# A change to a kernel

A Trainium2 kernel in raw Bass. Each change is traced through the code before it is run; then its result is given, and at the end why.

## The inputs

From the reference program:

~~~python
D_MODEL = 1024
BATCH = 1
SEQ = 512
DEPTH = 2
ROPE_THETA = 10000.0
QBLOCK = 128
NORM_EPS = 1e-6
NEG_INF = -1e30
MLA_HEADS = 8
MLA_Q_LORA = 384
MLA_KV_LORA = 256
MLA_NOPE = 64
MLA_ROPE = 32
MLA_V = 64
SWA_HEADS = 8
SWA_KV_HEADS = 2
SWA_HD = 64
SWA_WINDOW = 128
DIFF_HEADS = 4
DIFF_HD = 64
FOX_HEADS = 8
FOX_HD = 64
FORGET_BIAS_MEAN = 3.0
EVEN_WIDTH = MLA_HEADS * MLA_V + SWA_HEADS * SWA_HD
ODD_WIDTH = DIFF_HEADS * 2 * DIFF_HD + FOX_HEADS * FOX_HD
EVEN_SPLITS = [MLA_Q_LORA, MLA_KV_LORA, MLA_ROPE, SWA_HEADS * SWA_HD,
               SWA_KV_HEADS * SWA_HD, SWA_KV_HEADS * SWA_HD, EVEN_WIDTH]
ODD_SPLITS = [DIFF_HEADS * 2 * DIFF_HD, DIFF_HEADS * 2 * DIFF_HD, DIFF_HEADS * 2 * DIFF_HD,
              FOX_HEADS * FOX_HD, FOX_HEADS * FOX_HD, FOX_HEADS * FOX_HD, FOX_HEADS, ODD_WIDTH]
EVEN_IN = sum(EVEN_SPLITS)
ODD_IN = sum(ODD_SPLITS)
N_MIXERS = 2
CONV_WIDTH = 31
HGRN_HEADS = 8
HGRN_DK = D_MODEL // HGRN_HEADS
CHUNK = 64
D_FF = 4 * D_MODEL
def setup_inputs(seed=0):
    out = dict(first_inputs(seed))
    for name, value in second_inputs(seed + 1).items():
        if name != "x":
            out[name + "_2"] = value
    return out
def setup_inputs(seed=0):
    import zlib
    import numpy as np
    out = dict(_drawn_inputs(seed))
    spreads = {}
    factors = {'b_ada': 2.865,
     'g_pre': 4.902,
     'g_post': 6.233,
     'ev_q_norm': 8.0,
     'ev_kv_norm': 8.0,
     'ev_sinks': 8.0,
     'od_subln': 34.402,
     'norm1_g_2': 4.009,
     'ada_b_2': 2.728,
     'conv_dw_b_2': 21.962,
     'conv_ln_g_2': 5.139,
     'conv_ln_b_2': 43.147,
     'hgrn_lb_logits_2': 8.0,
     'hgrn_gn_g_2': 6.204,
     'norm2_g_2': 4.842}
    for name, (base, spread) in spreads.items():
        noise = np.random.default_rng([zlib.crc32(name.encode()), seed]).standard_normal(out[name].shape)
        drawn = base * np.exp(spread * noise) if base else spread * noise
        out[name] = __import__('jax').numpy.asarray(drawn.astype(out[name].dtype))
    for name, factor in factors.items():
        out[name] = (out[name] * factor).astype(out[name].dtype)
    return out
~~~

## The kernel

This version passes the check below. Parts that the changes do not touch are left out, as marked.

~~~python
import numpy as np
import concourse.bass as bass
from concourse import mybir
from contextlib import ExitStack
F32, F32R, BF16, U8 = mybir.dt.float32, mybir.dt.float32r, mybir.dt.bfloat16, mybir.dt.uint8
ALU, ACT, AX = mybir.AluOpType, mybir.ActivationFunctionType, mybir.AxisListType
P, S, D = 128, 512, 1024
C = D // P
NT = S // P
RING = 4
RAW_RING = 3
# ... lines 12 to 18 stand in the diff
TAPS = 31
# ... lines 20 to 22 left out
    at, where = 0, {}
# ... lines 24 to 27 left out
VECTORS, NV = columns([
# ... lines 29 to 32 left out
TABLES, NTAB = columns([("ident", P), ("ones", P), ("perm64", P), ("perm96", P), ("causal", P),
# ... lines 34 to 38 left out
        at, n = TABLES[name]
# ... lines 40 to 53 left out
    for name, dim, rows in (("64", 64, np.arange(P)), ("96", 32, np.arange(64, 96))):
# ... lines 55 to 80 left out
        at, n = VECTORS[name]
# ... lines 82 to 99 left out
def weight_tiles(I):
# ... lines 101 to 107 left out
    for rows in (slice(512, 1024), slice(0, 512)):
# ... lines 109 to 128 left out
    for n, t in enumerate(out):
# ... lines 130 to 136 stand in the diff
    return np.ascontiguousarray(np.broadcast_to(np.stack([I["c"][0], I["c_2"][0]])[None], (P, 2, D)))
N_TILES = 20 + 16 + 16 + 33 + 8 + 24 + 64 + 48 + 64
N_ADA = 144
PARTITION_END = 229344
class Signal:
    def __init__(self, sem):
        self.sem, self.total = sem, 0
    def take(self, n):
        m = Mark(self.sem, self.total)
        self.total += n
        return m
class Mark:
    def __init__(self, sem, base):
        self.sem, self.base = sem, base
    def at(self, k, less=0):
        return k + (self.base - less)
def build(nc, x_in, vec_in, tab_in, mask_in, w_in, ada_in, cond_in, out, upto=99):
    ctx = ExitStack()
    with ctx:
        sems = {}
        free_places = {"a_split": 2, "glu": 2}
        def signal(name):
            if name not in sems:
                sems[name] = Signal(ctx.enter_context(nc.semaphore(name)))
                sems[name].total = free_places.get(name, 0)
            return sems[name]
        def sb(name, shape, dt=F32):
            return ctx.enter_context(nc.sbuf_tensor(name, shape, dt))
        XT = sb("xT", [P, C, S])
        hh_at = (nc.sbuf_base + 31) // 32 * 32
        hl_at = hh_at + 4 * C * S
        HH, HL = sb("h_hi", [P, C, S], F32R), sb("h_lo", [P, C, S], F32R)
        assert nc.sbuf_base == hl_at + 4 * C * S
        RAW = sb("w_raw", [P, RAW_RING, D])
        WH, WL = sb("w_hi", [P, RING, D], F32R), sb("w_lo", [P, RING, D], F32R)
        ADA = sb("ada_raw", [P, ADA_RING, D])
        VEC, TAB = sb("vectors", [P, NV]), sb("tables", [P, NTAB])
        MASKS = sb("level_masks", [P, 2, len(LEVELS), P], U8)
        MOD, MODRAW = sb("mod", [P, N_ADA]), sb("mod_sums", [P, N_ADA])
        COND = sb("cond", [P, D])
        GAIN = sb("gains", [P, 64])
# ... lines 178 to 183 left out
        def view(kb, shape, size=None):
            n = int(np.prod(shape))
            a = AR[:, int(kb * 256):int(kb * 256) + n]
            if len(shape) == 1:
                return a
            names = "abcd"[:len(shape)]
            return a.rearrange(f"p ({' '.join(names)}) -> p {' '.join(names)}", **{names[i]: shape[i] for i in range(len(shape))})
        def place_at(name, offset, shape, dt=F32):
            return nc.alloc_sbuf_tensor_at(name, shape, dt, offset=offset)
        bank = [ctx.enter_context(nc.psum_tensor(f"bank{i}", [P, S], F32)) for i in range(8)]
        def vec(name, i=0, n=1):
            at, _ = VECTORS[name]
            return VEC[:, at + i:at + i + n]
        def tab(name, rows=slice(0, P), c0=0, n=None):
# ... lines 198 to 201 left out
        arrived = [ctx.enter_context(nc.semaphore(f"w_arrived{i}")) for i in range(RAW_RING)]
# ... lines 203 to 208 stand in the diff
        w_lo_ready = ctx.enter_context(nc.semaphore("w_lo_ready"))
        tile_done = ctx.enter_context(nc.semaphore("tile_done"))
        ada_summed = ctx.enter_context(nc.semaphore("ada_summed"))
        out_sent = ctx.enter_context(nc.semaphore("out_sent"))
        class Own:
            def __init__(self, name):
                self.sem, self.n = ctx.enter_context(nc.semaphore(name)), 0
# ... lines 216 to 219 left out
        def split_hi(eng, n):
            slot, raw, w = n % RING, n % RAW_RING, tile_width[n]
            eng.wait_ge(arrived[raw], 16 * (n // RAW_RING) + 16)
            eng.wait_ge(tile_done, n + 1)
            nc.scalar.activation(WH[:, slot, 0:w], RAW[:, raw, 0:w], ACT.Copy).then_inc(w_hi_ready, 1)
# ... lines 225 to 231 stand in the diff
        tile_width = []
        bank_read = {}
        def free_bank(pe, mark):
            if mark:
                pe.wait_ge(*mark)
        ada_given = [ADA_FIRST]
        def ada_next(tiles):
            places = {}
            for t in tiles:
                if ada_given[0] < N_ADA:
                    places[t] = (ada_given[0],)
                    ada_given[0] += 1
            return places
        class Stage:
# ... lines 246 to 248 left out
            def dve(self, e): pass
            def pool(self, e): pass
            def pe_step(self, e, i): self.pe(e)
            def act_step(self, e, i): self.act(e)
# ... lines 253 to 260 stand in the diff
                next_tile[0] += count
                tile_width.extend([K * M] * count)
                if isinstance(chunks, Mark):
                    chunks = [after(chunks, k) for k in range(K)]
# ... lines 265 to 271 left out
            def matmuls(self, t, ks):
                slot, o = (self.n0 + t) % RING, bank[self.banks[t]][0:self.M, :]
                for k in ks:
                    cols = slice(k * self.M, (k + 1) * self.M)
                    nc.tensor.matmul(o, WH[:, slot, cols], self.hi(k), start=(k == 0), stop=False)
# ... lines 277 to 289 stand in the diff
                for k in range(p * self.K // self.parts, (p + 1) * self.K // self.parts):
                    if self.chunks and t == 0 and self.chunks[k]:
                        pe.wait_ge(self.chunks[k].sem, self.chunks[k].at(1))
                    last = self.matmuls(t, (k,))
                if p == self.parts - 1:
                    last.then_inc(tile_done, 1)
            def evacuate(self, eng, t):
# ... lines 297 to 303 stand in the diff
                    if self.parts == 1:
                        self.evacuate(act, t)
# ... lines 306 to 312 stand in the diff
                    t = t - 1 if p == 1 or t == self.count else -1
# ... lines 314 to 321 left out
        class Interleaved(Project):
            def pe_part(self, pe, t, part):
                n = self.n0 + t
                if part == 0:
                    pe.wait_ge(w_lo_ready, n + 1 + RING)
                    free_bank(pe, self.before[t])
                last = self.matmuls(t, range(part * self.K // 4, (part + 1) * self.K // 4))
                if part == 3:
                    last.then_inc(tile_done, 1)
# ... lines 331 to 336 left out
        def plain_evac(dst, at, func=ACT.Copy, rows=slice(0, P)):
            place = dst if callable(dst) else lambda k: dst[:, k, :]
            def evac(eng, b, t, j, half, free):
                nc.scalar.activation(place(t + at)[rows, :], b[rows, :], func).then_inc(free.sem, 1)
# ... lines 341 to 358 stand in the diff
            slot = place % ADA_RING
            if a == 48:
                dve.wait_ge(cond_ready.sem, cond_ready.at(2))
            dve.wait_ge(ada_arrived[slot], 16 * (place // ADA_RING + 1))
            nc.vector.tensor_tensor_reduce(ADA[:, slot, :], ADA[:, slot, :], COND[:], 1.0, 0.0, ALU.mult, ALU.add,
                                           MODRAW[:, a:a + 1]).then_inc(ada_summed, 1)
        class ModBias(Stage):
            def __init__(self, first, end):
                self.first, self.end, self.read = first, end, signal("mod_ready").take(1)
            def dve(self, dve):
                dve.wait_ge(ada_summed, self.end)
                n = self.end - self.first
                nc.vector.tensor_tensor(MOD[:, self.first:self.end], MODRAW[:, self.first:self.end], vec("b_ada0", self.first, n), ALU.add).then_inc(self.read.sem, 1)
                dve.wait_ge(self.read.sem, self.read.at(1))
        def norm_scratch(kb):
            return view(kb, (2, S)), view(kb + 4, (2, S)), view(kb + 8, (2, S)), view(kb + 12, (S,)), view(kb + 14, (S,))
        class Norm(Stage):
# ... lines 376 to 437 left out
            def dve_step(self, dve, i):
# ... lines 439 to 472 left out
                if k >= 1:
# ... lines 474 to 476 left out
                    if self.func or not self.bias:
                        h = self.h if self.func else self.t
                        nc.vector.tensor_tensor(lo, h[:, j % 2, :], hi.bitcast(F32), ALU.subtract).then_inc(self.split.sem, 1)
                    else:
                        nc.vector.scalar_tensor_tensor(lo, self.t[:, j % 2, :], self.bias(j), hi.bitcast(F32), ALU.add, ALU.subtract).then_inc(self.split.sem, 1)
        schedule = []
        def run(s):
            for i in range(s.steps):
# ... lines 485 to 492 stand in the diff
                if self._act: self._act(e)
            def dve(self, e):
                if self._dve: self._dve(e)
        cond_ready = signal("cond_ready").take(2)
        consts_ready = signal("consts_ready").take(4)
# ... lines 498 to 520 stand in the diff
        class Tokens(Stage):
            def __init__(self, items, ready=(), banks=(6, 7)):
# ... lines 523 to 585 left out
            def __init__(self, items, on="pool"):
                self.items, self.on, self.steps = items, on, len(items)
                self.copied = signal("keys_copied_" + on).take(len(items))
# ... lines 589 to 757 left out
            def __init__(self, place):
                self.place = place
            def take(self, dve, g, read):
                nc.vector.tensor_copy(self.place(g), bank[7][:]).then_inc(read.sem, 1)
        class Gated:
            def __init__(self, n, gates, tmp, hi, lo, gated):
                self.gates, self.tmp, self.hi, self.lo, self.gated = gates, tmp, hi, lo, gated
                self.done = signal("out_split").take(n)
            def take(self, dve, g, read):
                dve.wait_ge(self.gated.sem, self.gated.at(g + 1))
                if g:
                    dve.wait_ge(self.done.sem, self.done.at(g))
                nc.vector.scalar_tensor_tensor(self.tmp[:], bank[7][:], 0.5, self.gates(g), ALU.mult, ALU.mult).then_inc(read.sem, 1)
                dve.wait_ge(read.sem, read.at(g + 1))
# ... lines 772 to 775 left out
        def weave(*tracks):
            order = []
            for n, (stage, start, every, *span) in enumerate(tracks):
                first, end = span or (0, stage.steps)
                order += [(start + every * (i - first), n, i, stage) for i in range(first, end)]
            for _, _, i, stage in sorted(order, key=lambda o: o[:3]):
                schedule.append((stage, i))
        def gate_gain(l):
            ready = signal("gains").take(1)
            def dve(d):
                nc.vector.tensor_tensor(GAIN[:, 8:16], MOD[:, 24 * l + 16:24 * l + 24], vec("g_post", 8 * l, 8), ALU.mult).then_inc(ready.sem, 1)
                d.wait_ge(ready.sem, ready.at(1))
# ... lines 788 to 791 left out
            def dve(d):
                nc.vector.scalar_tensor_tensor(GAIN[:, 0:8], MOD[:, at + 8:at + 16], 1.0, vec("g_pre", 8 * l, 8), ALU.add, ALU.mult).then_inc(ready.sem, 1)
                d.wait_ge(ready.sem, ready.at(1))
# ... lines 795 to 797 left out
        class GateProject(Project):
            def __init__(self, count, K, M, hi, lo, place, **more):
                self.place, self.turned_on = place, signal("gate_tanh").take(count)
                Project.__init__(self, count, K, M, hi, lo, [], self.times, evac_engine="dve", **more)
            def times(self, dve, b, t, j, half, free):
                dve.wait_ge(self.turned_on.sem, self.turned_on.at(t + 1))
                nc.vector.scalar_tensor_tensor(self.place(t), self.place(t), 1.0, b[:], ALU.add, ALU.mult).then_inc(free.sem, 1)
            def act_step(self, act, i):
                Project.act_step(self, act, i)
                t, p = i // self.parts, i % self.parts
                if t and (p == 1 or t == self.count):
# ... lines 809 to 821 stand in the diff
                      ready=[(after(a1.free, 3), 2)], sums=7)
            tv = Tokens([(Z[:, SV, :], 0, P, VS, after(a1.free, SV))], banks=(6,))
            whole = slice(0, P)
# ... lines 825 to 831 stand in the diff
            swa_out = Gated(4, lambda g: G[:, 4 + g, :], tmp, lambda g: SH[:, g, :], lambda g: SL[:, g, :], gates.free)
            swa = Attention([([(Z[64 * (h % 2):64 * (h % 2) + 64, SQ + h // 2, :], Z[64 * (h % 2):64 * (h % 2) + 64, SV - h // 4, :])],
# ... lines 834 to 840 stand in the diff
            low = slice(64, 96)
            r1 = Rope([(Z[low, KR, :], low, None)] + [(Q[low, h, :], low, after(pq.free, h)) for h in range(8)], "perm96", "cos96", "sin96",
# ... lines 843 to 849 left out
            mla_out = Gated(4, lambda g: G[:, g, :], tmp, lambda g: HH[:, g, :], lambda g: HL[:, g, :], after(gates.free, 4))
            mla = Attention([([(Q[0:96, h, :], KV[0:96, h, :])], (lambda j, h=h: VM[:, j, h, :])) for h in range(8)], 96.0 ** -0.5,
                            mla_out, E, PT, ready=[(swa_out.done, 4)], made={h: (after(r1.roped, h + 1), after(spread.copied, h)) for h in range(8)})
# ... lines 853 to 861 stand in the diff
            return (np0.t_ready, C)
        xready = even_layer()
        class HeadNorm(Stage):
            def __init__(self, items, gates, hi, lo, scale, sq, tmp, sums, ready, gated, free):
# ... lines 866 to 924 left out
        class Split(Stage):
            def __init__(self, src, n, hi, lo, ready):
                self.src, self.n, self.hi, self.lo, self.ready = src, n, hi, lo, ready
                self.high, self.split = signal("o_hi").take(n), signal("o_split").take(n)
# ... lines 929 to 933 left out
            def dve(self, dve):
                for k in range(self.n):
                    dve.wait_ge(self.high.sem, self.high.at(k + 1))
                    nc.vector.tensor_tensor(self.lo[:, k, :], self.src[:, k, :], self.hi[:, k, :].bitcast(F32), ALU.subtract).then_inc(self.split.sem, 1)
        final, final_src = xready, XT[:]
        lam_init = 0.8 - 0.6 * float(np.exp(-0.3))
        def odd_layer(xready):
            mod_gain(1)
            n1 = run(Norm(XT, C, lambda k: GAIN[:, k:k + 1], lambda k: MOD[:, 24 + k:25 + k], HH, HL, 0, ready=[xready]))
# ... lines 943 to 949 stand in the diff
            u, mn, NF, products = Z[0:8, FF, :], view(4, (S,))[0:8, :], view(82, (S,))[0:8, :], view(6, (2, 64))
# ... lines 951 to 958 left out
                step(1, nc.vector.tensor_scalar(u, u, vec("forget")[0:8, :], None, ALU.add))
# ... lines 960 to 971 left out
            def forget_act(a):
# ... lines 973 to 976 left out
                a.wait_ge(fg.sem, fg.at(6))
# ... lines 978 to 984 stand in the diff
                             ready=[(fg, 11), (r1.roped, 8), (tv.copied, 4)], lam=lamcol, dv=P)
            a2 = Project(12, C, P, HH, HL, [], plain_evac(Z, FQ), ada=ada_next(range(12)), banks=(0, 1, 2), parts=4)
# ... lines 987 to 995 left out
                            made={2 * g: (after(a2.free, g), after(a2.free, 4 + g), after(tf.copied, g)) for g in range(4)})
# ... lines 997 to 1002 stand in the diff
            ol = lambda k: HL[:, k, :] if k < 4 else FL[:, k - 4, :]
            yp = run(Project(8, C, P, oh, ol, [(hn.split, 4)], plain_evac(Y, 0), chunks=[None] * 4 + [after(fox_out.done, k) for k in range(4)], ada=ada_next(range(8))))
# ... lines 1005 to 1018 stand in the diff
                g = MOD[:, bass.ds(t + gate_at, 1)]
                nc.vector.scalar_tensor_tensor(x, b[:], g, x, ALU.mult, ALU.add).then_inc(free.sem, 1)
# ... lines 1021 to 1026 stand in the diff
                squared, a_hi, a_split = signal("a_squared").take(8), signal("a_hi").take(8), signal("a_split").take(8)
                relued = signal("relued").take(8)
                def evac(eng, b, t, j, half, free, squared=squared, a_split=a_split, relued=relued):
                    eng.wait_ge(a_split.sem, a_split.at(t, less=1))
                    nc.scalar.activation(R2[:, j % 2, :], b[:], ACT.Relu).then_inc(free.sem, 1)
                    eng.wait_ge(free.sem, free.at(t, less=-1))
                    nc.scalar.activation(A2[:, j % 2, :], R2[:, j % 2, :], ACT.Square).then_inc(squared.sem, 1)
                def work(eng, t, j, half, squared=squared, a_hi=a_hi, a_split=a_split):
                    eng.wait_ge(squared.sem, squared.at(t, less=-1))
                    nc.vector.tensor_copy(AH[:, bass.ds(t, 1), :].rearrange("p a s -> p (a s)"), A2[:, j % 2, :]).then_inc(a_hi.sem, 1)
# ... lines 1037 to 1052 stand in the diff
            padded = signal("u_padded").take(2)
# ... lines 1054 to 1066 left out
            def conv_work(eng, t, j, half):
# ... lines 1068 to 1074 left out
                eng.wait_ge(glu.sem, glu.at(c, less=-1))
                at, _ = VECTORS["dw_w"]
                bat, _ = VECTORS["dw_b"]
                nc.vector.tensor_scalar(y, u[:, 0:S], VEC[:, bass.ds(c * TAPS + at, 1)], VEC[:, bass.ds(c + bat, 1)], ALU.mult, ALU.add).then_inc(taps.sem, 1)
                for tap in range(1, TAPS):
# ... lines 1080 to 1089 stand in the diff
                self.h, self.buf, self.projected, self.woven = h, buf, projected, woven
                self.gated, self.mixed, self.logged = signal("gate_sigmoid").take(2), signal("gate_mixed").take(2), signal("gate_logged").take(2)
                self.kmul = signal("k_scaled").take(2)
            def act(self, act):
                B, K, Q, GF = (self.buf[k] for k in "B K Q GF".split())
# ... lines 1095 to 1114 left out
                    nc.vector.tensor_scalar(self.buf["K"][:, d, :], self.buf["K"][:, d, :], om, None, ALU.mult).then_inc(self.kmul.sem, 1)
# ... lines 1116 to 1120 left out
            def __init__(self, head, SQ, R, T):
                self.head, self.SQ, self.R, self.T = head, SQ, R, T
                self.squared, self.summed, self.rooted, self.applied = (signal(k).take(1) for k in ("o_squared", "o_square_summed", "o_square_read", "o_applied"))
                self.scaled = signal("o_rstd").take(1)
# ... lines 1125 to 1139 left out
        class HgrnHead(Stage):
# ... lines 1141 to 1222 left out
            def dve(self, dve):
                def order3(a, c):
                    return a.rearrange("p (b c) -> p b c", c=c)
                for d in range(2):
                    B = self.B[:, d, :]
# ... lines 1228 to 1292 left out
        def lower_bounds():
# ... lines 1294 to 1316 left out
                nc.scalar.activation(STAT[:, 64:80], STAT[:, 64:80], ACT.Exp).then_inc(s2.sem, 1)
# ... lines 1318 to 1324 stand in the diff
                          E2=view(43, (S,)), AX=view(45, (6 * P,)), VT=view(48, (NT, P)), OS=view(50, (S,)), ET=STAT[:, 90:94])
            T, SQ, R = view(52, (S,)), view(54, (S,)), view(56, (S,))
            OH = view(60, (8, S))
            def head_buffers(h):
                at = 14 * (h % 2)
                return dict(shared, Q=view(at, (S,)), K=view(at + 2, (2, S)), B=view(at + 6, (2, S)), VF=view(at + 10, (S,)), GF=view(at + 12, (S,)))
            def head_evac(buf):
                places = [buf["Q"], buf["B"][:, 0, :], buf["B"][:, 1, :], buf["VF"], buf["GF"]]
# ... lines 1333 to 1339 stand in the diff
                gates = run(Gates(h, buf, pj.free, woven))
# ... lines 1341 to 1347 left out
                tv = run(Tokens([(buf["VF"], 0, P, buf["VT"], None)], ready=ready, banks=(6,)))
                woven = Interleaved(5, C, P, HH, HL, [], head_evac(head_buffers(h + 1))) if h < 7 else None
                head = run(HgrnHead(h, buf, gates, tv, last_norm, woven))
                pj = woven
            run(Do(dve=head.add_directions))
            norm = run(HgrnNorm(head, SQ, R, T))
# ... lines 1354 to 1360 stand in the diff
        if upto >= 3:
# ... lines 1362 to 1374 left out
        @block.sync
        def _(sp):
            def weight(n):
                raw = n % RAW_RING
                sp.wait_ge(w_lo_ready, RING + 1 + n - RAW_RING)
                sp.dma_start(RAW[:, raw, 0:tile_width[n]], w_in[n, :, 0:tile_width[n]]).then_inc(arrived[raw], 16)
            def modulation(a):
                place = a - ADA_FIRST
                slot = place % ADA_RING
                if place >= ADA_RING:
# ... lines 1385 to 1395 stand in the diff
            assert order == list(range(ADA_FIRST, N_ADA))
# ... lines 1397 to 1403 stand in the diff
                    sp.dma_start(COND[:], cond_in[:, 1, :]).then_inc(cond_in_sbuf, 16)
                if a is not None and a + ADA_RING < N_ADA:
                    modulation(a + ADA_RING)
            sp.wait_ge(final[0].sem, final[0].at(final[1]))
            sp.dma_start(out.rearrange("(c p) s -> p c s", p=P), final_src).then_inc(out_sent, 16)
            sp.wait_ge(out_sent, 16)
        @block.tensor
        def _(pe):
            pe.sem_inc(tile_done, RING)
            for name, places in free_places.items():
                if name in sems:
                    pe.sem_inc(sems[name].sem, places)
# ... lines 1416 to 1418 left out
        def _(act):
            for s, i in schedule:
                s.act_step(act, i)
        @block.vector
        def _(dve):
            dve.sem_inc(w_lo_ready, RING)
            for s, i in schedule:
                s.dve_step(dve, i)
        @block.gpsimd
        def _(pool):
# ... lines 1429 to 1433 left out
    I = {k: np.ascontiguousarray(v) for k, v in inputs.items()}
# ... lines 1435 to 1450 left out
~~~

## The check

Each version is built for the chip and then run in the instruction-level simulator with its race detector on. The run must end, and the outputs must be finite and agree with the reference within bounds. A version can fail by a data race, a semaphore race, a deadlock, NaN or inf, wrong values, a read of memory that it has not written, or a refusal by the build. The simulator fills memory that was never written with NaN and refuses most reads of bytes that still belong to an earlier tile. The race detector takes semaphore waits and drains, with what follows from them, as order. Queue order serves between TensorE's matmuls and transposes, except in the row-tile case below; on another engine it does not order a compute instruction's write after an earlier compute instruction's read, whatever the distance. It also counts as data races, when nothing orders them, two engines on one PSUM bank and 32-partition quadrant, reads included; two matmuls from different row tiles of one tiling mode into one bank and quadrant; and two Pool instructions in which different Q7 cores both read or both write the same 16 partitions, the cores being counted from each operand's start partition. A wait on an engine's compute instruction covers its earlier compute instructions. Most reads of SBUF or PSUM bytes last written under another tensor's name are refused, padding included.

## Change 1, to the kernel above

~~~diff
--- before.py
+++ after.py
@@ -12,7 +12,6 @@
 AHEAD = RING - 1
 ADA_RING = 2
 ADA_FIRST = 16
-MOD_LATE = 89
 EPS = 1e-6
 MASKED = -1e30
 LEVELS = (64, 32, 16, 8, 4, 2, 1)
@@ -130,7 +129,8 @@
         full[n, :, :t.shape[1]] = t
     return full
 def ada_tiles(I):
-    out = [I["w_ada"][l][:, 128 * j:128 * j + 128].T for l in (0, 1) for j in range(24)]
+    first = [j for k in range(C) for j in (k, C + k)] + list(range(2 * C, 24))
+    out = [I["w_ada"][l][:, 128 * j:128 * j + 128].T for l in (0, 1) for j in (first if l == 0 else range(24))]
     out += [I["ada_w_2"][l][:, 128 * j:128 * j + 128].T for l in (0, 1) for j in range(48)]
     return np.ascontiguousarray(np.stack(out))
 def cond_rows(I):
@@ -203,6 +203,8 @@
         ada_arrived = [ctx.enter_context(nc.semaphore(f"ada_arrived{i}")) for i in range(ADA_RING)]
         first_ada = [ctx.enter_context(nc.semaphore(f"first_ada{i}")) for i in range(ADA_FIRST // 2)]
         cond_in_sbuf = ctx.enter_context(nc.semaphore("cond_in_sbuf"))
+        x_here = Mark(ctx.enter_context(nc.semaphore("x_here")), 0)
+        ones_here = Mark(ctx.enter_context(nc.semaphore("ones_here")), 0)
         vectors_in = ctx.enter_context(nc.semaphore("vectors_in"))
         inputs_in = ctx.enter_context(nc.semaphore("inputs_in"))
         w_hi_ready = ctx.enter_context(nc.semaphore("w_hi_ready"))
@@ -225,7 +227,7 @@
         def split_lo(eng, n):
             slot, raw, w = n % RING, n % RAW_RING, tile_width[n]
             eng.wait_ge(w_hi_ready, n + 1)
-            nc.vector.tensor_tensor(WL[:, slot, 0:w], RAW[:, raw, 0:w], WH[:, slot, 0:w].bitcast(F32), ALU.subtract).then_inc(w_lo_ready, 1)
+            eng.tensor_tensor(WL[:, slot, 0:w], RAW[:, raw, 0:w], WH[:, slot, 0:w].bitcast(F32), ALU.subtract).then_inc(w_lo_ready, 1)
         def after(mark, k):
             return Mark(mark.sem, mark.base + k)
         next_tile = [0]
@@ -253,8 +255,9 @@
             def dve_step(self, e, i): self.dve(e)
             def pool_step(self, e, i): self.pool(e)
         class Project(Stage):
-            def __init__(self, count, K, M, hi, lo, ready, evac, evac_engine="act", dve_work=None, chunks=None, ada=None, banks=(0, 1, 2, 3), parts=1):
-                self.ada, self.parts, self.steps = ada or {}, parts, count * parts + (1 if parts > 1 else 0)
+            def __init__(self, count, K, M, hi, lo, ready, evac, evac_engine="act", dve_work=None, chunks=None, ada=None, banks=(0, 1, 2, 3), parts=1, outer=1):
+                self.ada, self.parts, self.outer = ada or {}, parts, outer
+                self.steps = count * parts + (1 if parts > 1 else 0) - (outer - 1)
                 self.n0, self.count, self.K, self.M = next_tile[0], count, K, M
                 self.hi = hi if callable(hi) else lambda k: hi[:, k, :]
                 self.lo = lo if callable(lo) else lambda k: lo[:, k, :]
@@ -277,13 +280,30 @@
                     nc.tensor.matmul(o, WH[:, slot, cols], self.lo(k), start=False, stop=False)
                     last = nc.tensor.matmul(o, WL[:, slot, cols], self.hi(k), start=False, stop=(k == self.K - 1))
                 return last
+            def place_of(self, i):
+                t, p = i // self.parts, i % self.parts
+                return (t + self.outer - 1 if i else 0), p
+            def first_tiles(self, pe):
+                for k in range(self.K):
+                    for t in range(self.outer):
+                        if k == 0:
+                            pe.wait_ge(w_lo_ready, self.n0 + t + 1 + RING)
+                            free_bank(pe, self.before[t])
+                        if t == 0 and self.chunks[k]:
+                            pe.wait_ge(self.chunks[k].sem, self.chunks[k].at(1))
+                        last = self.matmuls(t, (k,))
+                        if k == self.K - 1:
+                            last.then_inc(tile_done, 1)
             def pe_step(self, pe, i):
-                t, p = i // self.parts, i % self.parts
+                t, p = self.place_of(i)
                 if t == self.count:
                     return
                 if i == 0:
                     for m, k in self.ready:
                         pe.wait_ge(m.sem, m.at(k))
+                    if self.outer > 1:
+                        self.first_tiles(pe)
+                        return
                 if p == 0:
                     pe.wait_ge(w_lo_ready, self.n0 + t + 1 + RING)
                     free_bank(pe, self.before[t])
@@ -297,7 +317,10 @@
                 eng.wait_ge(tile_done, self.n0 + t + 1 + RING)
                 self.evac(eng, bank[self.banks[t]], t, t % RING, t // 2, self.free)
             def act_step(self, act, i):
-                t, p = i // self.parts, i % self.parts
+                t, p = self.place_of(i)
+                for t in range(self.outer) if i == 0 else (t,):
+                    self.act_tile(act, t, p)
+            def act_tile(self, act, t, p):
                 if t < self.count and p == 0 and self.n0 + t + AHEAD < N_TILES:
                     split_hi(act, self.n0 + t + AHEAD)
                 if self.who == "act":
@@ -306,7 +329,10 @@
                     elif t and (p == 1 or t == self.count):
                         self.evacuate(act, t - 1)
             def dve_step(self, dve, i):
-                t, p = i // self.parts, i % self.parts
+                t, p = self.place_of(i)
+                for t in range(self.outer) if i == 0 else (t,):
+                    self.dve_tile(dve, t, p)
+            def dve_tile(self, dve, t, p):
                 if t < self.count and p == min(1, self.parts - 1) and self.n0 + t + AHEAD < N_TILES:
                     split_lo(dve, self.n0 + t + AHEAD)
                 if self.parts > 1:
@@ -341,18 +367,23 @@
             return evac
         class FirstAda(Stage):
             def __init__(self):
-                self.read = signal("mod_ready").take(1)
-            def dve(self, dve):
-                dve.wait_ge(cond_ready.sem, cond_ready.at(1))
-                dve.wait_ge(vectors_in, 16)
-                for t in range(ADA_FIRST):
-                    if t % 2 == 0:
-                        dve.wait_ge(first_ada[t // 2], 16)
+                self.steps = C
+                self.read = signal("mod_ready").take(C)
+                self.gained = signal("gains").take(C)
+            def dve_step(self, dve, k):
+                if k == 0:
+                    dve.wait_ge(cond_ready.sem, cond_ready.at(1))
+                    dve.wait_ge(vectors_in, 16)
+                dve.wait_ge(first_ada[k], 16)
+                for part in range(2):
+                    t, to = 2 * k + part, C * part + k
                     nc.vector.tensor_tensor_reduce(first_tiles[:, t, :], first_tiles[:, t, :], COND[:], 1.0, 0.0, ALU.mult, ALU.add,
-                                                   MODRAW[:, t:t + 1]).then_inc(ada_summed, 1)
-                dve.wait_ge(ada_summed, ADA_FIRST)
-                nc.vector.tensor_tensor(MOD[:, 0:ADA_FIRST], MODRAW[:, 0:ADA_FIRST], vec("b_ada0", 0, ADA_FIRST), ALU.add).then_inc(self.read.sem, 1)
-                dve.wait_ge(self.read.sem, self.read.at(1))
+                                                   MODRAW[:, to:to + 1]).then_inc(ada_summed, 1)
+                dve.wait_ge(ada_summed, 2 * k + 2)
+                nc.vector.tensor_tensor(MOD[:, k:C + k + 1:C], MODRAW[:, k:C + k + 1:C], vec("b_ada0", k, C + 1)[:, ::C], ALU.add).then_inc(self.read.sem, 1)
+                dve.wait_ge(self.read.sem, self.read.at(k + 1))
+                nc.vector.tensor_scalar(GAIN[:, k:k + 1], MOD[:, C + k:C + k + 1], 1.0, vec("g_pre", k), ALU.add, ALU.mult).then_inc(self.gained.sem, 1)
+                dve.wait_ge(self.gained.sem, self.gained.at(k + 1))
         first_tiles = view(0, (ADA_FIRST, D))
         def ada_tile(dve, a):
             place = a - ADA_FIRST
@@ -485,8 +516,10 @@
                 schedule.append((s, i))
             return s
         class Do(Stage):
-            def __init__(self, pe=None, act=None, dve=None):
-                self._pe, self._act, self._dve = pe, act, dve
+            def __init__(self, pe=None, act=None, dve=None, pool=None):
+                self._pe, self._act, self._dve, self._pool = pe, act, dve, pool
+            def pool(self, e):
+                if self._pool: self._pool(e)
             def pe(self, e):
                 if self._pe: self._pe(e)
             def act(self, e):
@@ -498,23 +531,21 @@
         def setup_act(act):
             act.wait_ge(cond_in_sbuf, 16)
             nc.scalar.activation(COND[:], COND[:], ACT.Silu).then_inc(cond_ready.sem, 1)
-            act.wait_ge(vectors_in, 16)
-            act.wait_ge(inputs_in, 48)
+        def first_hi(act):
             for n in range(AHEAD):
                 split_hi(act, n)
+        def first_lo(pool):
+            for n in range(AHEAD):
+                split_lo(pool, n)
         def setup_dve(dve):
-            dve.wait_ge(vectors_in, 16)
-            dve.wait_ge(inputs_in, 48)
+            dve.wait_ge(inputs_in, 32)
             for i, name in enumerate(("ident", "causal", "before")):
                 nc.vector.tensor_copy(BM[:, i, :], tab(name)).then_inc(consts_ready.sem, 1)
             nc.vector.tensor_copy(MASKS[:].rearrange("p a b c -> p (a b c)"), view(64, (2 * len(LEVELS) * P,))).then_inc(consts_ready.sem, 1)
-            for n in range(AHEAD):
-                split_lo(dve, n)
         def constants_pe(pe):
-            pe.wait_ge(inputs_in, 48)
+            pe.wait_ge(inputs_in, 32)
             pe.wait_ge(consts_ready.sem, consts_ready.at(4))
-        run(FirstAda())
-        run(Do(None, setup_act, setup_dve))
+        run(Do(None, setup_act))
         def second_cond_act(act):
             act.wait_ge(cond_in_sbuf, 32)
             nc.scalar.activation(COND[:], COND[:], ACT.Silu).then_inc(cond_ready.sem, 1)
@@ -809,13 +840,13 @@
                     act.wait_ge(tile_done, self.n0 + t + RING)
                     nc.scalar.activation(self.place(t - 1), bank[self.banks[t - 1]][:], ACT.Tanh, scale=0.5).then_inc(self.turned_on.sem, 1)
         def even_layer():
-            run(Do(pe=constants_pe))
-            mod_gain(0)
-            n1 = run(Norm(XT, C, lambda k: GAIN[:, k:k + 1], lambda k: MOD[:, k:k + 1], HH, HL, 0))
+            n1 = Norm(XT, C, lambda k: GAIN[:, k:k + 1], lambda k: MOD[:, k:k + 1], HH, HL, 0,
+                      scratch=(view(72, (2, S)), view(76, (2, S)), None, view(80, (S,)), None), ready=[(x_here, 16)])
+            weave((n1, -1, 0.1, 0, C), (FirstAda(), 0, 1), (n1, 1.5, 1, C, C + 1), (Do(act=first_hi, pool=first_lo), 1.6, 1), (n1, 2.6, 0.75, C + 1, 2 * C + 2))
             G, Q, KV, Z = view(0, (8, S)), view(16, (8, S)), view(32, (8, S)), view(48, (12, S))
             VM, VS, tmp = view(72, (NT, 8, 64)), view(80, (NT, P)), view(82, (S,))
             KR, SK, SV, SQ = 5, 6, 7, 8
-            a1 = Project(12, C, P, HH, HL, [], plain_evac(Z, 0), chunks=n1.split, ada=ada_next(range(12)))
+            a1 = Project(12, C, P, HH, HL, [], plain_evac(Z, 0), chunks=n1.split, ada=ada_next(range(12)), outer=3)
             nq = Norm(Z[:, 0:3, :], 3, lambda k: vec("q_norm", k), None, HH, HL, 0, scratch=(view(16, (2, S)), view(20, (2, S)), None, view(28, (S,)), None),
                       ready=[(a1.free, 3)], sums=6)
             nk = Norm(Z[:, 3:5, :], 2, lambda k: vec("kv_norm", k), None, HH, HL, 4, scratch=(view(24, (2, S)), view(72, (2, S)), None, view(30, (S,)), None),
@@ -825,7 +856,7 @@
             r2 = Rope([(Z[:, z, :], whole, after(a1.free, z)) for z in (SK, SQ, SQ + 1, SQ + 2, SQ + 3)], "perm64", "cos64", "sin64", view(44, (S,)), view(46, (S,)))
             keys = Copies([(Z[0:64, SV, :], Z[0:64, SK, :], (r2.roped, tv.copied)), (Z[64:128, SV, :], Z[0:64, SK, :], ()),
                            (Z[0:64, SK, :], Z[64:128, SK, :], ())], on="dve")
-            weave((a1, 0, 1), (nq, 3.2, 1, 0, 4), (nk, 6.4, 1, 0, 3), (r2, 7.3, 1, 0, 1), (tv, 8.4, 1), (keys, 8.5, 0.1), (r2, 9.3, 1, 1, 5))
+            weave((a1, 2, 1), (Do(constants_pe, None, setup_dve), 3.1, 1), (nq, 3.2, 1, 0, 4), (nk, 6.4, 1, 0, 3), (r2, 7.3, 1, 0, 1), (tv, 8.4, 1), (keys, 8.5, 0.1), (r2, 9.3, 1, 1, 5))
             SH, SL = place_at("swa_hi", arena_offset + 8 * 1024, [P, 4, S], F32R), place_at("swa_lo", arena_offset + 64 * 1024, [P, 4, S], F32R)
             late = lambda r: view(32 + 2 * r, (S,))
             gates = GateProject(8, C, P, HH, HL, lambda t: G[:, (t + 4) % 8, :], parts=4, ada=ada_next(range(8)))
@@ -834,7 +865,7 @@
                               (lambda j, h=h: VS[:, j, 64 * (h // 4):64 * (h // 4) + 64])) for h in range(8)], 64.0 ** -0.5,
                             swa_out, [late(r) for r in range(4)], [late(4), late(5)], ready=[(keys.copied, 3)], window=True, sink=True,
                             made={2 * g: (after(r2.roped, 1 + g),) for g in range(4)})
-            pq = Project(8, 3, 96, HH, HL, [(nq.split, 3)], plain_evac(Q, 0, rows=slice(0, 96)))
+            pq = Project(8, 3, 96, HH, HL, [(nq.split, 3)], plain_evac(Q, 0, rows=slice(0, 96)), ada=ada_next(range(0, 8, 2)))
             weave((swa, 0, 1), (gates, 0.3, 0.6), (nq, 20.4, 0.5, 4, 8), (nk, 22.4, 0.5, 3, 6), (pq, 24.6, 1))
             E, PT = [view(48 + 2 * r, (S,)) for r in range(4)], [view(56, (S,)), view(80, (S,))]
             pk = Project(8, 2, P, HH[:, 4:6, :], HL[:, 4:6, :], [(nk.split, 2)], plain_evac(KV, 0), banks=(0, 1))
@@ -853,9 +884,8 @@
             weave((mla, 0, 1), (pk, -5, 2), (r1, -3.8, 0.8, 0, 2), (tm, -3.5, 4), (spread, -2.2, 4), (r1, 1.2, 4, 2, 9), (y1, 11.3, 1.4))
             def add(eng, b, t, j, half, free):
                 nc.vector.tensor_tensor(Y(t), b[:], Y(t), ALU.add).then_inc(free.sem, 1)
-            y2 = run(Project(8, 4, P, HH, HL, [], add, evac_engine="dve", chunks=mla_out.done, ada=ada_next(range(8))))
-            run(ModBias(16, 48))
-            run(Do(act=second_cond_act))
+            y2 = run(Project(8, 4, P, HH, HL, [], add, evac_engine="dve", chunks=mla_out.done))
+            run(ModBias(16, 44))
             gate_gain(0)
             np0 = run(Norm(Y, C, lambda k: GAIN[:, 8 + k:9 + k], None, None, None, 0, ready=[(y2.free, 8)],
                            out=lambda k: XT[:, k, :], add=lambda k: XT[:, k, :]))
@@ -943,7 +973,7 @@
             G, Z = view(0, (8, S)), view(16, (25, S))
             DQ, DK, FF, DV, FQ, FK, FV = 0, 4, 8, 9, 13, 17, 21
             DVT, FVT = view(66, (NT, 4 * P)), view(74, (NT, 4 * P))
-            a1 = Project(13, C, P, HH, HL, [], plain_evac(Z, 0), chunks=n1.split, ada=ada_next(range(13)))
+            a1 = Project(13, C, P, HH, HL, [], plain_evac(Z, 0), chunks=n1.split, ada=ada_next((0, 1, 2, 3, 7, 8, 9, 10, 11, 12)), outer=3)
             whole = slice(0, P)
             r1 = Rope([(Z[:, i, :], whole, after(a1.free, i)) for i in range(8)], "perm64", "cos64", "sin64", view(0, (S,)), view(2, (S,)))
             tv = Tokens([(Z[:, DV + i, :], 0, P, DVT[:, :, i * P:(i + 1) * P], after(a1.free, DV + i)) for i in range(4)])
@@ -978,7 +1008,7 @@
                 nc.scalar.activation(STAT[:, 42:44], STAT[:, 40:42], ACT.Exp).then_inc(fa.sem, 1)
             signal("forget_steps").total = fg.base + 11
             forget = Do(None, forget_act, forget_dve)
-            weave((a1, 0, 1), (r1, 1.3, 1), (forget, 9.5, 1), (tv, 10.4, 1))
+            weave((a1, 2, 1), (Do(act=second_cond_act), 4.9, 1), (r1, 2.3, 1), (forget, 9.5, 1), (tv, 10.4, 1))
             E, PT = [view(2 * r, (S,)) for r in range(6)], [view(12, (S,)), view(14, (S,))]
             diff = Attention([([(Z[64 * m:64 * m + 64, DQ + h, :], Z[64 * m:64 * m + 64, DK + h, :]) for m in range(2)],
                                (lambda j, h=h: DVT[:, j, h * P:(h + 1) * P])) for h in range(4)], 64.0 ** -0.5, Keep(lambda h: Z[:, DV + h, :]), E, PT,
@@ -997,6 +1027,7 @@
             hn = HeadNorm([(Z[:, DV + h, :], vec("subln")) for h in range(4)], lambda h: G[:, h, :], lambda h: HH[:, h, :], lambda h: HL[:, h, :],
                           0.5 * (1.0 - lam_init), [view(66, (S,)), view(68, (S,))], view(70, (S,)), 3, (diff.out_read, 1), after(gates.free, 4), gates.n0 + 8 + RING)
             weave((fox, 0, 1), (gates, 0.2, 0.85), (hn, 2.4, 1, 0, 4), (hn, 6.4, 1, 4, 5), (hn, 8.4, 1, 5, 9), (hn, 29.4, 1, 9, 13))
+            run(ModBias(44, 48))
             gate_gain(1)
             Y = view(50, (8, S))
             oh = lambda k: HH[:, k, :] if k < 4 else FH[:, k - 4, :]
@@ -1005,14 +1036,13 @@
             np0 = run(Norm(Y, C, lambda k: GAIN[:, 8 + k:9 + k], None, None, None, 0, ready=[(yp.free, 8)],
                            out=lambda k: XT[:, k, :], add=lambda k: XT[:, k, :]))
             return (np0.t_ready, C)
-        def mod_gain2(l):
-            at = 48 + 48 * l
-            ready = signal("gains").take(2)
+        def mod_gain2(l, second):
+            at, to, norm = 48 + 48 * l + 24 * second, 16 + 8 * second, ("norm1", "norm2")[second]
+            ready = signal("gains").take(1)
             def dve(d):
-                nc.vector.scalar_tensor_tensor(GAIN[:, 16:24], MOD[:, at + 8:at + 16], 1.0, vec("norm1", 8 * l, 8), ALU.add, ALU.mult).then_inc(ready.sem, 1)
-                nc.vector.scalar_tensor_tensor(GAIN[:, 24:32], MOD[:, at + 32:at + 40], 1.0, vec("norm2", 8 * l, 8), ALU.add, ALU.mult).then_inc(ready.sem, 1)
-                d.wait_ge(ready.sem, ready.at(2))
-            run(Do(None, lambda a: a.wait_ge(ready.sem, ready.at(2)), dve))
+                nc.vector.scalar_tensor_tensor(GAIN[:, to:to + 8], MOD[:, at + 8:at + 16], 1.0, vec(norm, 8 * l, 8), ALU.add, ALU.mult).then_inc(ready.sem, 1)
+                d.wait_ge(ready.sem, ready.at(1))
+            run(Do(None, lambda a: a.wait_ge(ready.sem, ready.at(1)), dve))
         def residual(gate_at):
             def evac(eng, b, t, j, half, free):
                 x = XT[:, bass.ds(t, 1), :].rearrange("p a s -> p (a s)")
@@ -1021,6 +1051,9 @@
             return evac
         def mlp(l, xr):
             at = 48 + 48 * l
+            if l == 0:
+                run(ModBias(82, 90))
+            mod_gain2(l, 1)
             n2 = run(Norm(XT, C, lambda k: GAIN[:, 24 + k:25 + k], lambda k: MOD[:, at + 24 + k:at + 25 + k], HH, HL, 0, ready=[xr]))
             R2, A2 = view(0, (2, S)), view(4, (2, S))
             for g in range(4):
@@ -1037,16 +1070,16 @@
                     eng.wait_ge(a_hi.sem, a_hi.at(t, less=-1))
                     nc.vector.tensor_tensor(AL[:, bass.ds(t, 1), :].rearrange("p a s -> p (a s)"), A2[:, j % 2, :],
                                             AH[:, bass.ds(t, 1), :].rearrange("p a s -> p (a s)").bitcast(F32), ALU.subtract).then_inc(a_split.sem, 1)
-                run(Project(8, C, P, HH, HL, [], evac, dve_work=work, chunks=n2.split if g == 0 else None, ada=ada_next(range(8))))
+                run(Project(8, C, P, HH, HL, [], evac, dve_work=work, chunks=n2.split if g == 0 else None, ada=ada_next(range(8)), outer=3 if g == 0 else 1))
                 if l == 0 and g == 0:
-                    run(ModBias(MOD_LATE, 96))
+                    run(ModBias(90, 96))
                 p2 = run(Project(8, C, P, AH, AL, [], residual(at + 40), evac_engine="dve", chunks=a_split, ada=ada_next(range(7))))
             return (p2.free, 8)
         AH = nc.alloc_sbuf_tensor_at("a_hi_t", [P, 8, S], F32R, offset=arena_offset + 48 * 1024)
         AL = nc.alloc_sbuf_tensor_at("a_lo_t", [P, 8, S], F32R, offset=arena_offset + 64 * 1024)
         def conv_layer(xready):
-            run(ModBias(48, MOD_LATE))
-            mod_gain2(0)
+            run(ModBias(48, 82))
+            mod_gain2(0, 0)
             n1 = run(Norm(XT, C, lambda k: GAIN[:, 16 + k:17 + k], lambda k: MOD[:, 48 + k:49 + k], HH, HL, 0, ready=[xready]))
             W = S + 2 * PAD
             U, Y, SG = view(0, (8, W)), view(18, (8, S)), view(36, (2, S))
@@ -1080,10 +1113,10 @@
                     eng.wait_ge(taps.sem, taps.at(c * TAPS, less=-tap))
                     nc.vector.scalar_tensor_tensor(y, u[:, tap:tap + S], VEC[:, bass.ds(c * TAPS + (at + tap), 1)], y, ALU.mult, ALU.add).then_inc(taps.sem, 1)
                 eng.wait_ge(taps.sem, taps.at(c * TAPS, less=-TAPS))
-            pc = Project(16, C, P, HH, HL, [], conv_evac, dve_work=conv_work, chunks=n1.split)
+            pc = Project(16, C, P, HH, HL, [], conv_evac, dve_work=conv_work, chunks=n1.split, outer=2)
             run(pc)
             ln = run(Norm(Y, C, lambda k: vec("ln_g", k), lambda k: vec("ln_b", k), HH, HL, 0, scratch_kb=0, ready=[(taps, 8 * TAPS)], func=ACT.Silu, layer=True))
-            pr = run(Project(8, C, P, HH, HL, [], residual(48 + 16), evac_engine="dve", chunks=ln.split))
+            pr = run(Project(8, C, P, HH, HL, [], residual(48 + 16), evac_engine="dve", chunks=ln.split, ada=ada_next(range(8)), outer=3))
             return (pr.free, 8)
         class Gates(Stage):
             def __init__(self, h, buf, projected, woven):
@@ -1318,7 +1351,7 @@
             run(Do(None, act, dve))
         def hgrn(xr):
             run(ModBias(96, N_ADA))
-            mod_gain2(1)
+            mod_gain2(1, 0)
             lower_bounds()
             n1 = run(Norm(XT, C, lambda k: GAIN[:, 16 + k:17 + k], lambda k: MOD[:, 96 + k:97 + k], HH, HL, 0, ready=[xr]))
             shared = dict(A=view(28, (S,)), DX=view(30, (2, S)), X=view(34, (2, S)), QS=view(38, (6 * P,)), KE=view(41, (S,)),
@@ -1333,7 +1366,7 @@
                 def evac(eng, b, t, j, half, free):
                     nc.scalar.activation(places[t], b[:], ACT.Copy).then_inc(free.sem, 1)
                 return evac
-            pj = run(Project(5, C, P, HH, HL, [], head_evac(head_buffers(0)), chunks=n1.split))
+            pj = run(Project(5, C, P, HH, HL, [], head_evac(head_buffers(0)), chunks=n1.split, outer=3))
             woven, head, norm = None, None, None
             for h in range(8):
                 buf = head_buffers(h)
@@ -1354,7 +1387,7 @@
             run(Do(dve=lambda dve: norm.apply(dve, OH[:, 7, :], vec("gn", 7), head_buffers(7)["GF"])))
             last = (norm.applied, 1)
             so = run(Split(OH, C, HH, HL, ready=[last]))
-            pr = run(Project(8, C, P, HH, HL, [], residual(96 + 16), evac_engine="dve", chunks=so.split))
+            pr = run(Project(8, C, P, HH, HL, [], residual(96 + 16), evac_engine="dve", chunks=so.split, outer=3))
             return (pr.free, 8)
         if upto >= 2:
             final = xready = odd_layer(xready)
@@ -1385,11 +1418,14 @@
                     sp.wait_ge(ada_summed, a - ADA_RING + 1)
                 sp.dma_start(ADA[:, slot, :], ada_in[a, :, :]).then_inc(ada_arrived[slot], 16)
             sp.dma_start(COND[:], cond_in[:, 0, :]).then_inc(cond_in_sbuf, 16)
+            sp.dma_start(XT[:], x_in.rearrange("(c p) s -> p c s", p=P)).then_inc(x_here.sem, 16)
+            sp.dma_start(VEC[:], vec_in).then_inc(vectors_in, 16)
+            sp.dma_start(TAB[:, 0:2 * P], tab_in[:, 0:2 * P]).then_inc(ones_here.sem, 16)
             for g in range(ADA_FIRST // 2):
                 sp.dma_start(first_tiles[:, 2 * g:2 * g + 2, :], ada_in[2 * g:2 * g + 2, :, :].rearrange("a p m -> p a m")).then_inc(first_ada[g], 16)
-            sp.dma_start(VEC[:], vec_in).then_inc(vectors_in, 16)
-            sp.dma_start(XT[:], x_in.rearrange("(c p) s -> p c s", p=P)).then_inc(inputs_in, 16)
-            sp.dma_start(TAB[:], tab_in).then_inc(inputs_in, 16)
+                if 2 <= g < 2 + RAW_RING:
+                    weight(g - 2)
+            sp.dma_start(TAB[:, 2 * P:], tab_in[:, 2 * P:]).then_inc(inputs_in, 16)
             sp.dma_start(view(64, (2 * len(LEVELS) * P,)), mask_in).then_inc(inputs_in, 16)
             ada_behind = {s.n0 + t: a for s, i in schedule if i == 0 and isinstance(s, Project) for t, tiles in s.ada.items() for a in tiles}
             order = [ada_behind[n] for n in sorted(ada_behind)]
@@ -1397,7 +1433,8 @@
             for a in range(ADA_FIRST, ADA_FIRST + ADA_RING):
                 modulation(a)
             for n in range(N_TILES):
-                weight(n)
+                if n >= RAW_RING:
+                    weight(n)
                 a = ada_behind.get(n - RING)
                 if a == 47:
                     sp.wait_ge(ada_summed, 48)
~~~

### Trace

1. Hunks in order.
- `MOD_LATE` goes; `ada_tiles` interleaves shift and scale tiles for layer 0.
- New semaphores `x_here` and `ones_here`.
- `split_lo` calls `eng.tensor_tensor`.
- `Project` gains `outer`, `place_of`, `first_tiles`, `act_tile`, `dve_tile`.
- `FirstAda` becomes C steps that write MODRAW, MOD and GAIN.
- `Do` gains `pool`; setup splits into `first_hi` (ACT), `first_lo` (Pool), `setup_dve`, `constants_pe`; the `inputs_in` target falls from 48 to 32.
- `even_layer` weaves n1 with `FirstAda`; a1 gets `outer=3`; ADA tiles move (pq, odd a1, conv pr); ModBias ranges move; `second_cond_act` moves to the odd layer.
- `mod_gain2` is split in two.
- SP reorders its loads and cuts the TAB load in two.

2. `place_of` and the step count. With count 12, parts 1, outer 3: steps = 12 - 2 = 10. Step 0 covers tiles 0, 1, 2; step 1 gives t = 3; step 9 gives t = 11. With outer 1 nothing changes. ACT and DVE go through tiles in the same order as before; only PE's first tiles interleave by k.

3. Can `first_tiles` hang? PE needs `w_lo_ready` up to n0+3+RING, which is tiles n0..n0+2. These were split AHEAD = 3 tiles early, before the stage. `split_hi(n0+4)` waits for `tile_done` n0+5, that is tile n0, and PE does not need tile n0+4 in step 0. Banks 0, 1, 2 hold three separate accumulations, each with its own start at k = 0. No cycle arises. Every stage with outer > 1 passes `chunks`, so `self.chunks[k]` is never an index into None; mlp asks for 3 only at g == 0, where chunks is `n2.split`.

4. ADA counts. Even a1 takes 16..27, gates 28..35, pq four. The old total to 48 with y2's 8 leaves four in left-out lines, so the even layer ends at 44, matching `ModBias(16, 44)`. Odd a1 takes ten (44..53), a2 twelve (to 65), the left-out gates eight (old 89 = 48+13+12+8+8 confirms it), yp eight (to 81). `ModBias(48, 82)` fits; conv pr gives 82..89, and mlp g 0 gives 90..97, which covers `ModBias(90, 96)`.

5. Second COND. Tiles 0..3 of odd a1 carry 44..47 and tile 7 carries 48. SP issues weight n0+7, then waits `ada_summed` 48, which DVE supplies at tile 3. ACT's `second_cond_act` at 4.9 follows tile 4, whose `split_hi(n0+7)` needs only that already issued weight. Tile 7 waits `cond_ready.at(2)` later. This closes.

6. FirstAda columns. Step k reads tiles 2k and 2k+1, which `ada_tiles` now stores as j = k and C+k, and writes MODRAW columns k and C+k. `MOD[:, k:C + k + 1:C]` selects exactly those two columns, and `vec("b_ada0", k, C + 1)[:, ::C]` selects bias entries k and k+8. `ada_summed` reaches 16 after eight steps, the value later places assume. The apply step for chunk k runs at 2.6+0.75k, after `FirstAda` step k at k: for k = 7, 7.85 against 7.

7. Arena. `first_tiles` fills KB 0..64, the mask staging 64..71, n1's scratch 72..82, all disjoint. a1's Z covers 48..72, so tile 8 lands on the masks at 64 KB. `setup_dve` copies them at 3.1; `constants_pe` waits `consts_ready.at(4)` on PE at 3.1, before PE reaches tile 8, and ACT's evacuation waits for `tile_done`. That chain orders the overwrite after the copy.

8. Removed waits. Before, `run(Do(pe=constants_pe))` ran ahead of n1 and made PE wait `inputs_in` 48: XT, TAB and masks. ACT and DVE waited the same 48. Now `constants_pe` is at 3.1 of the second weave, after all of n1. What replaces it for n1? XT has `ready=[(x_here, 16)]`. For the first TAB slice, SP runs `sp.dma_start(TAB[:, 0:2 * P], tab_in[:, 0:2 * P]).then_inc(ones_here.sem, 16)`.

9. Who waits on `ones_here`? The diff names it twice: its creation and that increment. Left-out lines exist in the version before, where the name does not exist, so they cannot wait on it. No engine waits for the load of "ident" and "ones" before n1.

10. Who reads "ones" in n1? The Norm body is left out. Its scheme of squares, a `sums` bank and step C as a separate step points to a PE sum across partitions with `tab("ones")`; the semaphore's name says the same. That sum comes no later than step C, which runs at 1.5, before any `inputs_in` wait. Could another wait imply the load? `x_here` belongs to an earlier DMA and `first_ada` is waited for only by DVE, in `FirstAda`; the Trainium skill's DMA page says completion is not FIFO per issuing engine, and only the full 16 means the data landed. `inputs_in` counts the other slice and the masks, and no printed line waits for it before n1's sum. The PE read of TAB is therefore unordered against the DMA's write. In simulated time the small slice has probably landed by then, so the likely report is a race, not NaN.

11. `first_lo` on Pool. Both inputs and the output are SBUF, legal for Pool. Pool raises `w_lo_ready` to 5, 6, 7. `weight(3)` waits only for 5, and then ACT splits hi of 3 and DVE's `split_lo(3)` raises the same semaphore. No printed line puts DVE's increment after Pool's second and third, so waits for 6 or 7 could be met by different increments, unless left-out Norm work on Pool orders them. This comes later than n1's sum.

12. Other places. `mod_gain2` writes 16..23 or 24..31 with its own wait for one increment, and each run precedes its Norm. ACT's lost `vectors_in` wait is covered where it reads MOD after DVE results, since DVE waits `vectors_in` in FirstAda.

13. Weighing. The unguarded TAB read at n1's sum is met first on every schedule, given that the sum uses "ones". The `w_lo_ready` increments are a second candidate. The expected report is a data race between the TAB load and PE's read.

Verdict before the run: it fails with a data race (chance of passing: 6 in 100).

### Result

The version failed with a data race.

~~~text
RaceCondition: Single-core race (core 0)
READ(tables) without proper synchronization with prior op WRITE(tables) that updates ones_here to 16, but this READ only waited on ones_here >= 0. The prior op is SDMA packets on HWDGE queue of SP (qSPDynamicHW) engines 0,1,2,3,4,5,6,7,8,9,10,11,12,13,14,15 (#3 on engine 0).
Prior Instruction I-63 :  SP DMACopy out=[dt.float32@tables_set:[[2816, 128], [1, 256]]] in=[dt.float32@tables_dram_set:[[2816, 128], [1, 256]]] queue=qSPDynamicHW mode=Copy oob_is_err=True cce_op=AluOpType.bypass single_packet=False ant_dge_precooked=True  update:S[ones_here]+=16
Current Instruction I-926 :  PE Matmult wait:S[sq_ready]>=1 out=[dt.float32@bank4_set:[[512, 128], [1, 512]]] in=[dt.float32@arena_set+18432:[[21504, 128], [1, 512]], dt.float32@tables_set+128:[[2816, 128], [1, 128]]] start_tensor_calc=True stop_tensor_calc=False tile_size=(128, 128) tile_position=(0, 0)  update:S[sq_used]++1
~~~

## Trying a fix

Steps 9 and 10 found it: PE's I-926 reads "ones" (`tables_set+128`) with `sq_ready` as its own wait, unordered against SP's I-63, which raises `ones_here` to 16. PE needs that wait; `setup_dve` reads "ident" from that slice. Step 11's mixed `w_lo_ready` increments also need order.

~~~diff
--- before.py
+++ after.py
@@ -539,4 +539,5 @@
                 split_lo(pool, n)
         def setup_dve(dve):
+            dve.wait_ge(ones_here.sem, ones_here.at(16))
             dve.wait_ge(inputs_in, 32)
             for i, name in enumerate(("ident", "causal", "before")):
@@ -546,5 +547,5 @@
             pe.wait_ge(inputs_in, 32)
             pe.wait_ge(consts_ready.sem, consts_ready.at(4))
-        run(Do(None, setup_act))
+        run(Do(lambda pe: pe.wait_ge(ones_here.sem, ones_here.at(16)), setup_act))
         def second_cond_act(act):
             act.wait_ge(cond_in_sbuf, 32)
@@ -844,4 +845,5 @@
                       scratch=(view(72, (2, S)), view(76, (2, S)), None, view(80, (S,)), None), ready=[(x_here, 16)])
             weave((n1, -1, 0.1, 0, C), (FirstAda(), 0, 1), (n1, 1.5, 1, C, C + 1), (Do(act=first_hi, pool=first_lo), 1.6, 1), (n1, 2.6, 0.75, C + 1, 2 * C + 2))
+            run(Do(dve=lambda dve: dve.wait_ge(w_lo_ready, RING + AHEAD)))
             G, Q, KV, Z = view(0, (8, S)), view(16, (8, S)), view(32, (8, S)), view(48, (12, S))
             VM, VS, tmp = view(72, (NT, 8, 64)), view(80, (NT, P)), view(82, (S,))
~~~

PE waits for the full 16 before any matmul, and DVE waits before copying "ident". DVE's wait for 7 counts Pool's three splits, so its own increments follow them. SP issues the small slice before any blocking wait, and weights 0 to 2 need only the initial four, so no cycle arises. The remaining risk is a wait lost inside the left-out Norm body, or a fault in the later moved stages. Chance of passing: 70 in 100.

The patched version passed the check.

The run confirms that the three added waits build, end and pass in the simulator; the patched version was not run on a chip. It cures the fault: PE waits for `ones_here` at 16 before its first matmul. Whether the `setup_dve` wait or DVE's wait for 7 on `w_lo_ready` is needed was tested by no run alone. That step 11's increments "also need order" is therefore not shown: the left-out Norm lines may already order them. The split load and the early n1 stay.

## Why change 1 failed

The deciding rule is on the Trainium skill's DMA page: a DMA's bytes count as landed once its semaphore has its full count, and completion is not FIFO per issuing engine; here PE's read had only waited on `ones_here >= 0`. Before the change, PE's wait for `inputs_in` at 48, run ahead of n1, protected the whole table.

A chip has the same hazard: by the DMA page, PE could read TAB before the load lands and sum with stale values. Whether timing would expose it is not run.

The trace in hindsight. Steps 8 and 9 decided it: the removed 48 wait, then `ones_here` named twice with no wait. The result settles the doubt of step 10: PE reads the "ones" block against squares in n1's first scratch view, at 72 KiB, as guessed from the left-out Norm body. That step C "runs at 1.5" stands in the printed weave, and the message, with `wait:S[sq_ready]>=1`, `start_tensor_calc=True` and `stop_tensor_calc=False`, shows I-926 to be the first matmul of n1's sum.

The recounts hold: `ModBias(16, 44)`, 82 and 90; step 5's second COND after tile 4; the 72..82 scratch.

Step 11's second candidate, Pool and DVE both raising `w_lo_ready`, stays untested. The patched version puts DVE's wait for 7 ahead of its first a1 split.

To carry over. When a change splits a load or moves a setup wait, list each new completion semaphore and find a wait on it that is ordered before the first read of those bytes, on the reading engine or on one whose later work the reader waits for. A wait on an earlier DMA from the same queue, as `x_here` is here, does not stand in for it.
